# A change to a kernel

A Trainium2 kernel in raw Bass. Each change is traced through the code before it is run; then its result is given, and at the end why.

## The inputs

From the reference program:

~~~python
D_MODEL = 1024
BATCH = 1
SEQ = 1024
DEPTH = 1
GRID_W = 64
CTX_LEN = 256
EPS = 1e-6
ROPE_THETA = 10000.0
Q_BLOCK = 128
BRANCH_WIDTH = D_MODEL // 2
N_BRANCH = 3
DA_HEADS = 4
DA_V_DIM = BRANCH_WIDTH // DA_HEADS
DA_QK_DIM = DA_V_DIM // 2
POOL_WINDOWS = (2, 4, 8, 16)
POOL_GROUPS = 4
POOL_GROUP = BRANCH_WIDTH // POOL_GROUPS
WA_HEAD_DIM = 64
WA_HEADS = BRANCH_WIDTH // WA_HEAD_DIM
WA_KV_HEADS = 2
WA_GROUP = WA_HEADS // WA_KV_HEADS
WA_WINDOW = 128
WA_BLOCK = 128
D_FF = ((8 * D_MODEL + 3 * 256 - 1) // (3 * 256)) * 256
IN_SPLITS = (
    DA_HEADS * 2 * DA_QK_DIM,
    DA_HEADS * 2 * DA_QK_DIM,
    DA_HEADS * DA_V_DIM,
    BRANCH_WIDTH,
    WA_HEADS * WA_HEAD_DIM,
    WA_KV_HEADS * WA_HEAD_DIM,
    WA_KV_HEADS * WA_HEAD_DIM,
    N_BRANCH * D_MODEL,
)
kernel_name = 'hybrid_diffattn_pool_swa_adaln_block'
_drawn_inputs = setup_inputs
def setup_inputs(seed: int = 0) -> dict:
    key = jax.random.key(seed)
    ks = jax.random.split(key, 17)
    def nrm(k, shape, s):
        return jax.random.normal(k, shape, jnp.float32) * s
    return {
        'x': nrm(ks[0], (BATCH, SEQ, D_MODEL), 1.0),
        'c': nrm(ks[1], (BATCH, D_MODEL), 1.0),
        'ctx': nrm(ks[2], (BATCH, CTX_LEN, D_MODEL), 1.0),
        'c_ctx': nrm(ks[3], (D_MODEL,), 1.0),
        'w_ada': nrm(ks[4], (DEPTH, D_MODEL, 6 * D_MODEL), 0.5 * D_MODEL ** -0.5),
        'b_ada': nrm(ks[5], (DEPTH, 6 * D_MODEL), 0.02),
        'norm_g': 1.0 + nrm(ks[6], (DEPTH, 4, D_MODEL), 0.02),
        'w_in': nrm(ks[7], (DEPTH, D_MODEL, IN_WIDTH), D_MODEL ** -0.5),
        'da_lambda': nrm(ks[8], (DEPTH, 4, DA_QK_DIM), 0.1),
        'da_subln_g': 1.0 + nrm(ks[9], (DEPTH, DA_V_DIM), 0.02),
        'pool_w': nrm(ks[10], (DEPTH, POOL_GROUPS, POOL_GROUP, POOL_GROUP), POOL_GROUP ** -0.5),
        'pool_scale': 1.0 + nrm(ks[11], (DEPTH, BRANCH_WIDTH), 0.02),
        'wa_sink': nrm(ks[12], (DEPTH, WA_HEADS), 0.5),
        'w_branch': nrm(ks[13], (DEPTH, N_BRANCH, BRANCH_WIDTH, D_MODEL), BRANCH_WIDTH ** -0.5),
        'w_out': nrm(ks[14], (DEPTH, D_MODEL, D_MODEL), D_MODEL ** -0.5),
        'w_ffn_in': nrm(ks[15], (DEPTH, D_MODEL, 2 * D_FF), D_MODEL ** -0.5),
        'w_ffn_out': nrm(ks[16], (DEPTH, D_FF, D_MODEL), D_FF ** -0.5),
    }
def setup_inputs(seed=0):
    import zlib
    import numpy as np
    out = dict(_drawn_inputs(seed))
    spreads = {}
    factors = {'norm_g': 4.145, 'da_lambda': 5.024, 'da_subln_g': 8.0, 'pool_scale': 8.0, 'wa_sink': 8.0}
    for name, (base, spread) in spreads.items():
        noise = np.random.default_rng([zlib.crc32(name.encode()), seed]).standard_normal(out[name].shape)
        drawn = base * np.exp(spread * noise) if base else spread * noise
        out[name] = jnp.asarray(drawn.astype(out[name].dtype))
    for name, factor in factors.items():
        out[name] = (out[name] * factor).astype(out[name].dtype)
    return out
~~~

## The kernel

This version passes the check below. Parts that the changes do not touch are left out, as marked.

~~~python
import math
from contextlib import ExitStack
import numpy as np
import concourse.bass as bass
from concourse import mybir
F32 = mybir.dt.float32
F32R = mybir.dt.float32r
BF16 = mybir.dt.bfloat16
ALU = mybir.AluOpType
ACT = mybir.ActivationFunctionType
AX = mybir.AxisListType
P = 128
D = 1024
SEQ = 1024
CTX = 256
TOK = SEQ + CTX
KC = D // P
TL = SEQ // P
TT = TOK // P
HALF = 512
NH = SEQ // HALF
# ... lines 22 to 31 left out
BC = BW // P
# ... lines 33 to 41 left out
def parts_product(pe, out, stat, mov, first, last, onto=False):
# ... lines 43 to 46 left out
class Chain:
    def __init__(self, eng, sem, base=0):
        self.eng, self.sem, self.base, self.n = eng, sem, base, 0
    def did(self, ins):
        ins.then_inc(self.sem, 1)
        self.n += 1
    def settle(self):
        self.eng.wait_ge(self.sem, self.base + self.n)
    def link(self, ins):
        self.did(ins)
        self.settle()
def wide_product(pe, outs, stat, movs, first, last):
    sh, sl = stat
    for out, (mh, ml) in zip(outs, movs):
        pe.matmul(out, sh, mh, start=first, stop=False)
        pe.matmul(out, sh, ml, start=False, stop=False)
    for out, (mh, ml) in zip(outs, movs):
        mm = pe.matmul(out, sl, mh, start=False, stop=last)
    return mm
def overlay(nc, skip, name, shape, dtype=F32, side="left"):
    with ExitStack() as held:
        if skip:
            held.enter_context(nc.sbuf_tensor(f"{name}_skip", [P, skip], F32, side=side))
        return held.enter_context(nc.sbuf_tensor(name, shape, dtype, side=side))
def mixer_in(nc, sem, block, banks, io, keep):
# ... lines 72 to 76 left out
    UN = [(c, k) for c in range(3) for k in range(KC)]
    CH = [range(0, 4), range(4, 8), range(8, 10)]
    PAIRS = "ggrgrururgrgr" + "g" * 7
    NP = len(PAIRS)
    order = {kind: [p for p in range(NP) if PAIRS[p] == kind] for kind in "gru"}
    before = lambda kinds, p: sum(PAIRS[i] in kinds for i in range(p))
    assert [len(order[k]) for k in "gru"] == [12, 6, 2]
    with ExitStack() as ctx:
        sb = lambda n, s, d=F32: ctx.enter_context(nc.sbuf_tensor(n, s, d))
# ... lines 86 to 100 left out
        ring = sb("ring", [P, PRODUCTS, 2, KH, P], F32R)
# ... lines 102 to 106 left out
        t1, u2 = keep["gate_row"][:, 0:HALF], keep["gate_row"][:, HALF:D]
        ctx_full = [keep["gate_row"][:, j * CTX:(j + 1) * CTX] for j in range(4)]
        kc_st = [ost[:, 2 + j, :].rearrange("p (a n) -> p a n", a=2) for j in range(2)]
        w_hi = [ring[:, i, 0, :, :] for i in range(PRODUCTS)]
        w_lo = [ring[:, i, 1, :, :] for i in range(PRODUCTS)]
# ... lines 112 to 127 left out
        LATE = [14, 15, 16, 17]
# ... lines 129 to 131 left out
        cond, econd, silu = sb("cond", [P, 2, KC]), sb("econd", [P, 2, KC]), sb("silu", [P, KC, 2])
# ... lines 133 to 136 left out
        rows = spare[0:2, 512:1024].rearrange("p (a n) -> p a n", a=2)
# ... lines 138 to 140 left out
        small_in, x_in = sem("in_small"), {c: sem(f"in_x{c}") for c in (1, 2)}
        cond_in = sem("in_cond")
# ... lines 143 to 145 left out
        sq_done, mean_ready, rs_ready, xn_ready = sem("in_sq"), sem("in_mean"), sem("in_rs"), sem("in_xn")
        turned, full_ready, hi_ready, dve = sem("in_turned"), sem("in_full"), sem("in_hi"), sem("in_dve")
# ... lines 148 to 157 left out
        s_ready, w_hi_ready, w_lo_ready, acc_done = sem("pr_s"), sem("pr_w_hi"), sem("pr_w_lo"), sem("pr_acc")
        t1_ready, p5_ready, z_ready, u2_ready = sem("pr_t1"), sem("pr_p5"), sem("pr_z"), sem("pr_u2")
        c11, c12, c21, c22, sigmoids = sem("pr_c11"), sem("pr_c12"), sem("pr_c21"), sem("pr_c22"), sem("pr_sig")
# ... lines 161 to 418 left out
            def values(t):
                act.wait_ge(v_done, t + 1)
                if t >= 2:
                    act.wait_ge(v_out[t % 2], 16 * (t // 2))
                for n in range(2):
                    act.activation(v_st[t % 2][:, n * VW:(n + 1) * VW], banks[2 * (t % 2) + n][:, 0:VW], ACT.Copy).then_inc(v_copied, 1)
# ... lines 425 to 595 left out
            def weight_lo(p, i):
                pool.wait_ge(w_hi_ready, p * PRODUCTS + i + 1)
                pool.tensor_tensor(w_lo[i], source(p, i), w_hi[i].bitcast(F32), ALU.subtract).then_inc(w_lo_ready, 1)
# ... lines 599 to 877 left out
    for part, a in ((0, 0), (1, HD)):
# ... lines 879 to 888 left out
    for dst, a, part in ((k_st, 0, 0), (k_st, HD, 1), (k_sw, 0, 1), (k_sw, HD, 0)):
# ... lines 890 to 892 left out
        for part, a in ((0, 0), (1, HD)):
            src = io["qk"][8 + 2 * kv + n, part].rearrange("(s d) n -> d s n", d=HD)
            sp.dma_start(qs[n][a:a + HD, :, 0:SEQ].bitcast(F32), src[:, :, 0:SEQ]).then_inc(landed, 16)
def diff(nc, sem, block, banks, io, keep):
    psum, ident, neg_lam, o, ss = keep["psum"], keep["ident"], keep["neg_lam"], keep["o"], keep["o_ss"]
    TILES = DA_HEADS * TL
    LAG_TURN, LAG_AV = 2, 3
    COLS = [(0, HALF), (HALF, HALF), (2 * HALF, TOK - 2 * HALF)]
    with ExitStack() as ctx:
        sb = lambda n, s, d=F32: ctx.enter_context(nc.sbuf_tensor(n, s, d))
# ... lines 903 to 916 left out
        WW = SEQ + 2 * PAD
        G, PIECES, RING_P = len(POOL_WINDOWS), 2 * KC, 3
# ... lines 919 to 922 left out
        stage_in = sem("da_stage_in")
        u_in, u_used, piece_used, pool_step = sem("da_u_in"), sem("da_u_used"), sem("da_piece_used"), sem("da_pool")
        piece_in = [sem(f"da_piece_in{j}") for j in range(RING_P)]
        head_in = [keep["head0_in"], sem("da_head_in1")]
        products_end, last = keep["products"], keep["last_reads"]
        sc_done, neg_ready, exp_done = ([sem(f"da_{n}{s}") for s in range(2)] for n in ("sc", "neg", "exp"))
        a_ready, av_done, o_ready, sq_done, dve = sem("da_a"), sem("da_av"), sem("da_o"), sem("da_sq"), sem("da_dve")
# ... lines 930 to 936 stand in the diff
        STEPS = TILES + LAG_AV
        def slot(i, what):
            n = 3 * (i - LAG_TURN) + RING.index(what)
            return n % 2, n // 2
        @block.sync
        def _(sp):
            def load_piece(n):
                if n >= RING_P:
                    sp.wait_ge(piece_used, n - RING_P + 1)
# ... lines 946 to 948 left out
            for done in ("c22", "c12", "c21"):
                sp.wait_ge(last[done], last["pairs"])
# ... lines 951 to 956 stand in the diff
                        sp.wait_ge(*out)
                if g:
                    sp.wait_ge(u_used, g)
                sp.dma_start(upad[:, PAD:PAD + SEQ], io["u"][g]).then_inc(u_in, 16)
                sp.dma_start(inv[:], io["inv_count"][g:g + 1, :].to_broadcast([P, SEQ])).then_inc(u_in, 16)
# ... lines 962 to 982 left out
        def _(pool):
# ... lines 984 to 987 left out
            for g, w in enumerate(POOL_WINDOWS):
                pool.wait_ge(u_in, 32 * (g + 1))
                src, width, step, i = upad, WW, 1, 0
                while step < w:
                    dst = win[i]
                    ch.link(pool.tensor_tensor(dst[:, 0:width - step], src[:, 0:width - step], src[:, step:width], ALU.add))
                    src, width, step, i = dst, width - step, 2 * step, 1 - i
                other = win[i]
                ch.link(pool.tensor_tensor(other[:, 0:SEQ], src[:, PAD - w // 2:PAD - w // 2 + SEQ], inv[:], ALU.mult))
                ch.link(pool.tensor_tensor(other[:, 0:SEQ], other[:, 0:SEQ], upad[:, PAD:PAD + SEQ], ALU.subtract))
                pool.sem_inc(u_used, 1)
                ch.link(pool.tensor_copy(pooled_hi[:, g, :], other[:, 0:SEQ]))
                ch.link(pool.tensor_tensor(pooled_lo[:, g, :], other[:, 0:SEQ], pooled_hi[:, g, :].bitcast(F32), ALU.subtract))
            silu_x = keep["silu_x"]
            pool.wait_ge(*keep["last_gate"])
# ... lines 1003 to 1008 stand in the diff
                pool.tensor_tensor(out, piece[:, 0, :], piece[:, 1, :], ALU.add).then_inc(piece_used, 1)
        @block.tensor
        def _(pe):
            def use(i, what):
                b, used = slot(i, what)
                pe.wait_ge(free[b], used + 1)
                return b, banks[6 + b]
# ... lines 1016 to 1159 left out
    for tile, a, part in ((dst[0], 0, 0), (dst[0], HD, 1), (dst[1], 0, 1), (dst[1], HD, 0)):
        sp.dma_start(tile[a:a + HD].bitcast(F32), k[part, kv * HD:(kv + 1) * HD, first:first + w]).then_inc(landed, 16)
def window(nc, sem, block, banks, io, keep):
    psum, ident, y_hi, y_lo = keep["psum"], keep["ident"], keep["y_hi"], keep["y_lo"]
    o_da, ss, sub_g = keep["o"], keep["o_ss"], keep["sub_g"]
    KU = 2 * TL
    UN = WA_KV * KU
    BAND = 3 * P
    KEYS = CTX + BAND
    GROUPS = 2 * BC
# ... lines 1170 to 1172 left out
    with ExitStack() as ctx:
        sb = lambda n, s, d=F32: ctx.enter_context(nc.sbuf_tensor(n, s, d))
# ... lines 1175 to 1185 left out
        (pw_hi, pw_lo), pw = keep["pw"], keep["wa_pw"]
        row_in_sb = [keep["rows"][:, n, :] for n in range(4)]
# ... lines 1188 to 1193 stand in the diff
        pool_step = sem("wa_pool")
        pw_ready, pooled_ready, late_ready, late_out = sem("wa_pw"), sem("wa_pooled"), sem("wa_late"), sem("wa_late_out")
        ss_ready, root_ready, rms_ready, on_ready, ya_hi_ready = (
            sem(f"wa_{n}") for n in ("ss", "root", "rms", "on", "ya_hi"))
        sc_done, neg_ready, exp_done = ([sem(f"wa_{n}{s}") for s in range(2)] for n in ("sc", "neg", "exp"))
        es_in_ready, es_ready, o_ready, yc_hi_ready, dve = (sem(f"wa_{n}") for n in ("es_in", "es", "o", "yc_hi", "dve"))
        turned, free = ([sem(f"wa_{n}{b}") for b in range(4)] for n in ("turned", "free"))
        def at(u):
            kv, rest = divmod(u, KU)
# ... lines 1203 to 1205 left out
            return [0, 1] + [2 + b for b in range(max(blk - 1, 0), min(blk + 2, TL))]
        def squares(u):
# ... lines 1208 to 1213 stand in the diff
                ring["av", i - 2, 0] = len(ring)
            if 0 <= i - 1 < UN:
                for part in range(len(squares(i - 1))):
# ... lines 1217 to 1222 stand in the diff
            if i in DA_STEPS:
                ring["da", DA_STEPS.index(i), 0] = len(ring)
            if i in POOL_STEPS:
                ring["pool", POOL_STEPS.index(i), 0] = len(ring)
# ... lines 1227 to 1232 stand in the diff
        def _(sp):
            def load_v(kv, landed):
# ... lines 1235 to 1240 stand in the diff
            for i in range(2):
                sp.dma_start(row_in_sb[2 * i], io["b_ada"][0:1, (2 + 3 * i) * D:(3 + 3 * i) * D].to_broadcast([P, D])).then_inc(rows_in, 16)
                sp.dma_start(row_in_sb[2 * i + 1], io["norm_g"][1 + 2 * i:2 + 2 * i, :].to_broadcast([P, D])).then_inc(rows_in, 16)
            sp.wait_ge(*att["late"])
            for n in range(2):
                for part, a in ((0, 0), (1, HD)):
                    src = io["qk"][10 + n, part].rearrange("(s d) n -> d s n", d=HD)
                    for s, y in enumerate((y_hi, y_lo)):
                        sp.dma_start(y[2][a:a + HD, 2 + n, :].bitcast(F32), src[:, s, 0:SEQ]).then_inc(q1_in, 16)
# ... lines 1250 to 1264 left out
        def _(pe):
            def use(what, u, part=0):
                b, used = slot(what, u, part)
                pe.wait_ge(free[b], used + 1)
                return b, banks[4 + b]
# ... lines 1270 to 1330 left out
            def pool_product(g):
                b, bank = use("pool", g)
# ... lines 1333 to 1335 left out
                parts_product(pe, bank, weight, (y_part(y_hi, 1, g), y_part(y_lo, 1, g)), True, True).then_inc(turned[b], 1)
            def row_sum(n):
                if n == 0:
                    pe.wait_ge(ones_ready, 1)
# ... lines 1340 to 1354 stand in the diff
                if i in DA_STEPS:
# ... lines 1356 to 1361 stand in the diff
                keys = len(tiles_of(u)) * P
                act.wait_ge(neg_ready[s], u + 1)
                act.wait_ge(sc_done[s], u + 1)
                if u >= 2:
                    b, used = slot("turn", u - 2, len(squares(u - 2)) - 1)
                    act.wait_ge(turned[b], used + 1)
                act.activation(e[u % 2][s][:, 0:keys], psum[:, 2 * s * HALF + CTX:2 * s * HALF + CTX + keys], ACT.Exp, scale=SCALE,
                               bias=neg_m[:, u % 2, s:s + 1], accum_out=sums[:, u % 2, s:s + 1]).then_inc(exp_done[s], 1)
# ... lines 1370 to 1372 left out
            def copy_out(u):
                b, used = slot("turn", u, 0)
# ... lines 1375 to 1377 left out
                act.activation(pt[u % 2][:, 0, 0:4, :], banks[4 + b].rearrange("p (k n) -> p k n", n=P), ACT.Copy)\
                   .then_inc(free[b], 1)
            def output_hi(u):
                kv, blk, pair = at(u)
                b, used = slot("out", u)
                act.wait_ge(turned[b], used + 1)
                act.activation(y_hi[2][:, kv * 2 + pair, blk * P:(blk + 1) * P], banks[4 + b][:, 0:P], ACT.Copy).then_inc(yc_hi_ready, 1)
            def row_copy(n):
# ... lines 1386 to 1391 stand in the diff
            def da_hi(g):
                b, used = slot("da", g)
                act.wait_ge(turned[b], used + 1)
                act.wait_ge(late_out, 16)
                act.activation(y_part(y_hi, 0, g), banks[4 + b], ACT.Copy, scale=sub_g[:, 0:1]).then_inc(ya_hi_ready, 1)
            def pool_hi(g):
# ... lines 1398 to 1403 stand in the diff
                act.sem_inc(exp_done[s], 1)
            act.wait_ge(*att["last_out"])
            for b in range(4):
                act.sem_inc(free[b], 1)
            for i in range(STEPS):
# ... lines 1409 to 1422 left out
                        row_copy(n)
                if i in DA_STEPS:
# ... lines 1425 to 1430 stand in the diff
            pool.memset(ones, 1.0).then_inc(ones_ready, 1)
            pool.wait_ge(rows_in, 64)
            ch = Chain(pool, pool_step)
            for i, out in enumerate((gate_row[:], late_row)):
# ... lines 1435 to 1443 left out
            for g in range(GROUPS):
                if g >= 2:
# ... lines 1446 to 1451 stand in the diff
                kv, blk, pair = at(u)
                keys, head = len(tiles_of(u)) * P, kv * WA_GROUP + 2 * pair + s
# ... lines 1454 to 1487 left out
            def output_lo(u):
                kv, blk, pair = at(u)
                b, used = slot("out", u)
# ... lines 1491 to 1493 left out
            def da_lo(g):
                b, used = slot("da", g)
                v.wait_ge(ya_hi_ready, g + 1)
                v.scalar_tensor_tensor(out=y_part(y_lo, 0, g), in0=banks[4 + b], scalar=sub_g[:, 0:1],
                                       in1=y_part(y_hi, 0, g).bitcast(F32), op0=ALU.mult, op1=ALU.subtract).then_inc(free[b], 1)
            def pool_lo(g):
                b, used = slot("pool", g)
                v.wait_ge(pooled_ready, g + 1)
# ... lines 1502 to 1508 stand in the diff
                    sinks(i)
                if i == 3:
                    v.wait_ge(*att["squares"])
                    v.tensor_scalar(ss[:], ss[:], 1.0 / DA_V, EPS, ALU.mult, ALU.add).then_inc(ss_ready, 1)
# ... lines 1513 to 1528 left out
def split_runs(todo):
    runs = []
    for n, (s, k) in enumerate(todo):
        if runs and runs[-1][1] == s:
            runs[-1][3] += 1
# ... lines 1534 to 1543 stand in the diff
        w_hi = [sb(f"b_hi{j}", [P, 3, BC, P], F32R) for j in range(2)]
# ... lines 1545 to 1644 stand in the diff
    RAW = 4
    FH = TL // 2
    PRODUCTS = 7
    LAST = TL - 1
    stage = keep["stage"]
    with ExitStack() as ctx:
        sb = lambda n, s, d=F32: ctx.enter_context(nc.sbuf_tensor(n, s, d))
        w_in = keep["o_in"] + [sem(f"rs_w_in{j}") for j in (2, 3)]
        with ExitStack() as first:
            fb = lambda n, s, d=F32: first.enter_context(nc.sbuf_tensor(n, s, d))
            w_hi, w_lo = fb("o_hi", [P, KC, D], F32R), fb("o_lo", [P, KC, D], F32R)
# ... lines 1656 to 1660 left out
        w_raw = [w[:] for w in stage] + [xn[:], full[:].rearrange("p k q -> p (k q)")]
        x_in, x_out = ([sem(f"rs_{n}{j}") for j in range(2)] for n in ("x_in", "x_out"))
        w_hi_ready, w_lo_ready, m_hi_ready, m_lo_ready = (sem(f"rs_{n}") for n in ("w_hi", "w_lo", "m_hi", "m_lo"))
        acc_done, ss_ready, mean_ready, root_ready, taken = (sem(f"rs_{n}") for n in ("acc", "ss", "mean", "root", "taken"))
        x_ready, xn_ready, turned, full_ready, h_ready, sums_done, dve = (
            sem(f"rs_{n}") for n in ("x", "xn", "turned", "full", "h", "sums", "dve"))
# ... lines 1667 to 1674 left out
        i_in = keep["i_in"]
# ... lines 1676 to 1682 left out
        src = {T2: h2[:, 0:KH, 0:HALF], B22: h2[:, KH:KC, HALF:SEQ], T4: h2[:, KH:KC, 0:HALF]}
        t1, u2 = row[:, 0:HALF], row[:, HALF:SEQ]
        out = [h2[:, 2 * j:2 * j + 2, HALF:SEQ] for j in range(2)]
        fw_hi_ready, fw_lo_ready, s_ready, prod_done, t1_ready, p5_ready, z_ready, u2_ready, fx_ready, silu_ready, f_ready, fdve = (
            sem(f"fi_{n}") for n in ("w_hi", "w_lo", "s", "acc", "t1", "p5", "z", "u2", "x", "silu", "f", "dve"))
        w0_hi, w0_lo, prod0 = sem("fi_w0_hi"), sem("fi_w0_lo"), sem("fi_acc0")
# ... lines 1689 to 1712 left out
        def pairs(eng, step, own=1):
# ... lines 1714 to 1780 left out
            def product(i, q, ready=lambda k: None):
                mh, ml = MOVING[i]
                for k in range(KH):
                    ready(k)
                    mm = parts_product(pe, banks[4 * (q % 2) + BANK[i]], (f_hi[i][:, k, :], f_lo[i][:, k, :]),
                                       (mh[:, k, :], ml[:, k, :]), k == 0 and i not in ONTO, k == KH - 1, i in ONTO)
                return mm
# ... lines 1788 to 2007 left out
            def weight_lo(p, q, i):
                pool.wait_ge(fw_hi_ready, p * PRODUCTS + i + 1)
                pool.tensor_tensor(f_lo[i], source(q, i), f_hi[i].bitcast(F32), ALU.subtract).then_inc(fw_lo_ready, 1)
# ... lines 2011 to 2216 left out
def ffn_out_buffers(nc, sem, io, keep):
    with ExitStack() as ctx:
        sb = lambda n, s, d=F32: ctx.enter_context(nc.sbuf_tensor(n, s, d))
# ... lines 2220 to 2222 left out
        late = [[sb(f"u_{n}{j}", [P, w], F32R) for j in (2, 3)] for n, w in (("hi", D), ("lo", D), ("fhi", HALF), ("flo", HALF))]
    T_HI = KC * HALF
    first = [[overlay(nc, T_HI + D * (2 * j + n), f"u_{part}{j}", [P, D], F32R, "right") for j in range(2)]
             for n, part in enumerate(("hi", "lo"))]
# ... lines 2227 to 2231 left out
    w_raw, w_in = keep["stage"], keep["u_in"]
# ... lines 2233 to 2235 left out
        act.activation(b["w_hi"][k][:], w_raw[k][:], ACT.Copy).then_inc(b["w_hi_sem"], 1)
# ... lines 2237 to 2244 left out
        v.tensor_tensor(b["w_lo"][k][:], w_raw[k][:], b["w_hi"][k][:].bitcast(F32), ALU.subtract).then_inc(b["w_lo_sem"], 1)
# ... lines 2246 to 2253 left out
    psum, f_raw, f_in, w_raw, w_in = keep["psum"], keep["f_raw"], keep["f_in"], keep["stage"], keep["u_in"]
# ... lines 2255 to 2260 left out
        w_hi, w_lo, f_hi, f_lo, y, x, row, junk, ss = (b[n] for n in ("w_hi", "w_lo", "f_hi", "f_lo", "y", "x", "row", "junk", "ss"))
        before = keep["ffn"]
        x_in, row_in = [sem(f"fo_x_in{t}") for t in range(T)], sem("fo_row_in")
        w_hi_ready, w_lo_ready, f_hi_ready, f_lo_ready, acc_k = (b[n + "_sem"] for n in ("w_hi", "w_lo", "f_hi", "f_lo", "acc_k"))
        acc_done = sem("fo_acc")
        ss_ready, mean_ready, root_ready, y_ready, out_ready, stored, dve = (
            sem(f"fo_{n}") for n in ("ss", "mean", "root", "y", "out", "stored", "dve"))
        def halves(eng, step, between, own=False):
# ... lines 2269 to 2329 left out
            def tile(c, q, t, j):
                for n in range(NH):
                    mm = parts_product(pe, banks[2 * t + n],
                                       (f_hi[j][:, t * P:(t + 1) * P], f_lo[j][:, t * P:(t + 1) * P]),
                                       (w_hi[j][:, n * HALF:(n + 1) * HALF], w_lo[j][:, n * HALF:(n + 1) * HALF]),
                                       q == 0, q == FC - 1)
                return mm
# ... lines 2337 to 2423 left out
    rows = SEQ // GRID_W
# ... lines 2425 to 2454 left out
    w_br = a(np.asarray(w_branch)[0].reshape(3, BC, P, KC, P).transpose(3, 2, 0, 1, 4))
# ... lines 2456 to 2468 left out
def program(nc, io, upto=99):
    with ExitStack() as ctx:
        lasting = lambda name: ctx.enter_context(nc.semaphore(name))
        taken = []
        def sem(name):
            taken.append(nc.alloc_semaphore(name=name))
            return taken[-1]
        tensor = lambda stack, n, s, d=F32, side="left": stack.enter_context(nc.sbuf_tensor(n, s, d, side=side))
        psum = ctx.enter_context(nc.psum_tensor("psum", [P, 8 * HALF], F32))
        banks = [psum[:, i * HALF:(i + 1) * HALF] for i in range(8)]
        keep = {"psum": psum, "silu_x": tensor(ctx, "silu_x", [P, KC]), "ident": tensor(ctx, "ident", [P, P]),
                "neg_lam": tensor(ctx, "neg_lam", [P, 1]), "sub_g": tensor(ctx, "sub_g_sb", [P, 1]),
                "gate_row": tensor(ctx, "gate_row", [P, D]),
                "A2": tensor(ctx, "A2", [P, KC]), "B2": tensor(ctx, "B2", [P, KC])}
        attention = ctx.enter_context(ExitStack())
        ROOM = 2 * SEQ + 4 * TOK + TT * P
        keep["room"] = overlay(nc, 0, "room", [P, ROOM], F32, "right")
        keep["pw"] = [overlay(nc, skip, n, [P, 4, P], F32R, "right") for skip, n in ((0, "pool_w_hi"), (4 * P, "pool_w_lo"))]
# ... lines 2487 to 2492 stand in the diff
        keep["head0"] = keep["head0"][1:] + keep["head0"][:1]
        keep["head0_in"], keep["qk_in"] = lasting("da_head_in0"), lasting("wa_qk_in")
        both = ctx.enter_context(ExitStack())
        block = both.enter_context(nc.Block())
        with ExitStack() as first:
# ... lines 2498 to 2503 stand in the diff
        keep["o_ss"] = tensor(attention, "o_squares", [P, DA_HEADS * TL], F32, "right")
# ... lines 2505 to 2510 stand in the diff
        diff(nc, sem, block, banks, io, keep)
        if upto < 5:
            both.close()
            return
        keep["b_in"] = [lasting(f"b_in{j}") for j in range(2)]
        if True:
            keep["b_raw"] = [tensor(ys, f"b_raw{j}", [P, 3, BC, P]) for j in range(2)]
            for j, part in enumerate(("hi", "lo")):
                if j == 0:
                    keep["rows"] = overlay(nc, 0, "rows", [P, 4, D])
                    keep["early"] = overlay(nc, 4 * D, "early", [P, 2 * D])
                y0 = tensor(ys, f"y_{part}0", [P, BC, SEQ], F32R)
# ... lines 2523 to 2539 stand in the diff
                keep["b1_hi"] = tensor(h2, "b1_hi", [P, KC, HALF], F32R)
                keep["b1_lo"] = tensor(h2, "b1_lo", [P, KC, HALF], F32R)
# ... lines 2542 to 2557 left out
    io = {k: nc.dram_tensor(f"in_{k}", a.shape, mybir.dt.from_np(a.dtype), kind="ExternalInput").ap()
          for k, a in laid.items()}
    for k, shape in SCRATCH.items():
        io[k] = nc.dram_tensor(f"{k}_dram", shape, F32, kind="Internal").ap()
# ... lines 2562 to 2565 left out
~~~

## The check

Each version is built for the chip and then run in the instruction-level simulator with its race detector on. The run must end, and the outputs must be finite and agree with the reference within bounds. A version can fail by a data race, a semaphore race, a deadlock, NaN or inf, wrong values, a read of memory that it has not written, or a refusal by the build. The simulator fills memory that was never written with NaN and refuses most reads of bytes that still belong to an earlier tile. The race detector takes semaphore waits and drains, with what follows from them, as order. Queue order serves between TensorE's matmuls and transposes, except in the row-tile case below; on another engine it does not order a compute instruction's write after an earlier compute instruction's read, whatever the distance. It also counts as data races, when nothing orders them, two engines on one PSUM bank and 32-partition quadrant, reads included; two matmuls from different row tiles of one tiling mode into one bank and quadrant; and two Pool instructions in which different Q7 cores both read or both write the same 16 partitions, the cores being counted from each operand's start partition. A wait on an engine's compute instruction covers its earlier compute instructions. Most reads of SBUF or PSUM bytes last written under another tensor's name are refused, padding included.

## Change 1, to the kernel above

~~~diff
--- before.py
+++ after.py
@@ -930,7 +930,7 @@
         turned, free = ([sem(f"da_{n}{b}") for b in range(2)] for n in ("turned", "free"))
         const, const_in, const_ready = keep["wa_const"], keep["wa_const_in"], keep["wa_const_ready"]
         mask = keep["gate_row"][:, 0:3 * P]
-        keep["attention"] = {"products": (av_done, TILES), "late": (piece_used, PIECES), "squares": (sq_done, TILES + 1),
+        keep["attention"] = {"cleared": (piece_used, 7), "loaded": (stage_in, 32), "products": (av_done, TILES), "late": (piece_used, PIECES), "squares": (sq_done, TILES + 1),
                              "last_out": (o_ready, TILES), "exps": [[(exp_done[0], TILES + 1)], [(exp_done[1], TILES + 1)]]}
         RING = ("last", "low", "high")
         KEYS = {"low": range(0, 4), "high": range(4, 8), "last": range(8, TT)}
@@ -951,6 +951,8 @@
             for dst, src in ((mask, io["mask"]), (const["pscale"][:], io["pool_scaleT"]),
                              (const["sink"][:], io["wa_sink"].to_broadcast([P, WA_HEADS]))):
                 sp.dma_start(dst, src).then_inc(const_in, 16)
+            for dst, src in zip(keep["cond_small"], ("b_adaT", "norm_gT")):
+                sp.dma_start(dst, io[src]).then_inc(keep["cond_in"], 16)
             for g in range(G):
                 if g == 0:
                     for out in keep["u_out"]:
@@ -1003,6 +1005,9 @@
             for n in range(PIECES):
                 out, piece = keep["late_rows"][:, n * P:(n + 1) * P], late_w[n % RING_P]
                 pool.wait_ge(piece_in[n % RING_P], 16 * (n // RING_P + 1))
+                if n == 6:
+                    pool.wait_ge(av_done, 2 * TL)
+                    nc.clear_and_free_semaphores(keep["past"])
                 ch.link(pool.tensor_tensor(piece[:], piece[:], silu_x[:].unsqueeze(2).to_broadcast([P, KC, P]), ALU.mult))
                 for k in (4, 2):
                     ch.link(pool.tensor_tensor(piece[:, 0:k, :], piece[:, 0:k, :], piece[:, k:2 * k, :], ALU.add))
@@ -1188,6 +1193,12 @@
         late_row, ones = keep["early"][:, 0:D], keep["early"][:, D:D + P]
         late_rows, gate_row = keep["late_rows"], keep["gate_row"]
         const_ready, const_in, att = keep["wa_const_ready"], keep["wa_const_in"], keep["attention"]
+        one, (bias_t, norm_t, m2) = sb("one", [P, 1]), keep["cond_small"]
+        small_in = keep["cond_in"]
+        A2, B2 = keep["A2"], keep["B2"]
+        one_ready, cond_done = sem("wa_one"), sem("wa_cond")
+        passed = sem("wa_passed")
+        first = keep["merge_first"]
         qk_in, v_in, v1_in, rows_in, pw_in = keep["qk_in"], sem("wa_v_in"), sem("wa_v1_in"), sem("wa_rows_in"), sem("wa_pw_in")
         q1_in, kc1_in, k1_in = sem("wa_q1_in"), sem("wa_kc1_in"), [sem(f"wa_k1_in{n}") for n in range(2)]
         ones_ready, sums_read = sem("wa_ones"), sem("wa_sums_read")
@@ -1208,6 +1219,7 @@
             todo = [(s, k) for s in range(2) for k in range(len(tiles_of(u)))]
             return [todo[n:n + 4] for n in range(0, len(todo), 4)]
         STEPS = UN + 3
+        COND_STEPS = (0, 1)
         ring = {}
         for i in range(STEPS):
             if 0 <= i - 2 < UN:
@@ -1217,6 +1229,9 @@
                     ring["turn", i - 1, part] = len(ring)
             if 0 <= i - 3 < UN:
                 ring["out", i - 3, 0] = len(ring)
+            for n in range(2):
+                if i == COND_STEPS[n]:
+                    ring["cond", n, 0] = len(ring)
             for n in range(4):
                 if i == ROW_STEPS[n]:
                     ring["row", n, 0] = len(ring)
@@ -1227,6 +1242,12 @@
         def slot(what, u, part=0):
             n = ring[what, u, part]
             return n % 4, n // 4
+        def last_use(b):
+            return free[b], max(n // 4 for n in ring.values() if n % 4 == b) + 2
+        def final(what, u):
+            b, used = slot(what, u)
+            return free[b], used + 2
+        keep["branches"] = {"rows": final("out", UN - 1), "ring": [last_use(b) for b in range(4)]}
         def y_part(part, branch, g):
             return part[branch][:, g // NH, g % NH * HALF:(g % NH + 1) * HALF]
         @block.sync
@@ -1235,6 +1256,8 @@
                 v = io["vals"][DA_HEADS].rearrange("t p (g d) -> g p t d", g=WA_KV)[kv]
                 sp.dma_start(val[kv][:, 2:TT, :], v[:, 0:TL, :]).then_inc(landed, 16)
                 sp.dma_start(val[kv][:, 0:2, :], v[:, TL:TT, :]).then_inc(landed, 16)
+            sp.wait_ge(*att["cleared"])
+            sp.sem_inc(passed, 1)
             load_v(0, v_in)
             for done in ("products", "last_out", "squares"):
                 sp.wait_ge(*att[done])
@@ -1340,15 +1363,36 @@
                     pe.wait_ge(*att["late"])
                 b, bank = use("row", n)
                 pe.matmul(bank, ones, late_rows[:, n * HALF:(n + 1) * HALF], start=True, stop=True).then_inc(turned[b], 1)
+            def cond_sums(part):
+                b, bank = use("cond", part)
+                if part == 0:
+                    pe.wait_ge(one_ready, 1)
+                    pe.wait_ge(*att["loaded"])
+                for n in range(KC):
+                    mm = pe.matmul(bank[:, n:n + 1], keep["stage"][part][:, n * P:(n + 1) * P], one[:], start=True, stop=True)
+                mm.then_inc(turned[b], 1)
+            pe.wait_ge(*att["cleared"])
+            pe.sem_inc(passed, 1)
             for i in range(STEPS):
                 if i < UN:
                     scores(i)
+                if i == UN + 1:
+                    for s in range(2):
+                        pe.wait_ge(exp_done[s], UN + 1)
+                    pe.wait_ge(*final("da", GROUPS - 1))
+                    first["product"](pe, 0)
+                if i == UN + 2:
+                    pe.wait_ge(*final("pool", GROUPS - 1))
+                    first["product"](pe, 1)
                 if 0 <= i - 2 < UN:
                     products(i - 2)
                 if 0 <= i - 1 < UN:
                     turn(i - 1)
                 if 0 <= i - 3 < UN:
                     out(i - 3)
+                for n in range(2):
+                    if i == COND_STEPS[n]:
+                        cond_sums(n)
                 for n in range(4):
                     if i == ROW_STEPS[n]:
                         row_sum(n)
@@ -1356,6 +1400,9 @@
                     turn_da(DA_STEPS.index(i))
                 if i in POOL_STEPS:
                     pool_product(POOL_STEPS.index(i))
+            for b in range(2):
+                pe.wait_ge(*last_use(b))
+            pe.wait_ge(*final("out", UN - 1))
         @block.scalar
         def _(act):
             def exp(u, s):
@@ -1386,6 +1433,8 @@
                 b, used = slot("row", n)
                 act.wait_ge(turned[b], used + 1)
                 out = (gate_row, late_row)[n // NH]
+                if n == 0:
+                    act.wait_ge(cond_done, 2)
                 act.activation(out[:, n % NH * HALF:(n % NH + 1) * HALF], banks[4 + b], ACT.Copy).then_inc(sums_read, 1)
                 act.wait_ge(sums_read, n + 1)
                 act.sem_inc(free[b], 1)
@@ -1398,6 +1447,8 @@
                 b, used = slot("pool", g)
                 act.wait_ge(turned[b], used + 1)
                 act.activation(y_part(y_hi, 1, g), banks[4 + b], ACT.Copy, scale=pscale[:, g // NH:g // NH + 1]).then_inc(pooled_ready, 1)
+            act.wait_ge(*att["cleared"])
+            act.sem_inc(passed, 1)
             for done in att["exps"]:
                 act.wait_ge(*done[0])
             for s in range(2):
@@ -1425,6 +1476,9 @@
                     da_hi(DA_STEPS.index(i))
                 if i in POOL_STEPS:
                     pool_hi(POOL_STEPS.index(i))
+                if i == UN:
+                    for n in range(3):
+                        first["act"](act, n)
         @block.gpsimd
         def _(pool):
             pool.wait_ge(*att["products"])
@@ -1446,6 +1500,8 @@
                     pool.wait_ge(ya_hi_ready, g - 1)
                 nc.gpsimd.tensor_tensor(on[g % 2][:], o_da[:, 4 * g:4 * g + 4, :],
                                         ss[:, 4 * g:4 * g + 4].unsqueeze(2).to_broadcast([P, 4, P]), ALU.mult).then_inc(on_ready, 1)
+            for n in range(3):
+                first["pool"](pool, n)
         @block.vector
         def _(v):
             def maximum(ch, u, s):
@@ -1502,7 +1558,22 @@
                 v.scalar_tensor_tensor(out=y_part(y_lo, 1, g), in0=banks[4 + b], scalar=pscale[:, g // NH:g // NH + 1],
                                        in1=y_part(y_hi, 1, g).bitcast(F32), op0=ALU.mult, op1=ALU.subtract).then_inc(free[b], 1)
             ch = Chain(v, dve)
+            v.wait_ge(*att["cleared"])
+            v.sem_inc(passed, 1)
+            v.memset(one[:], 1.0).then_inc(one_ready, 1)
             for i in range(STEPS):
+                if i - 1 in COND_STEPS:
+                    n = COND_STEPS.index(i - 1)
+                    b, used = slot("cond", n)
+                    v.wait_ge(small_in, 32)
+                    v.wait_ge(turned[b], used + 1)
+                    ins = v.tensor_tensor(m2[:, n * KC:(n + 1) * KC], banks[4 + b][:, 0:KC], bias_t[:, (3 + n) * KC:(4 + n) * KC], ALU.add)
+                    ins.then_inc(free[b], 1)
+                    v.wait_ge(free[b], used + 2)
+                if i - 1 == COND_STEPS[-1]:
+                    v.tensor_copy(B2[:], m2[:, 0:KC]).then_inc(cond_done, 1)
+                    v.scalar_tensor_tensor(out=A2[:], in0=m2[:, KC:2 * KC], scalar=1.0, in1=norm_t[:, 2, :], op0=ALU.add,
+                                           op1=ALU.mult).then_inc(cond_done, 1)
                 if i < UN:
                     maximum(ch, i, 0)
                     maximum(ch, i, 1)
@@ -1534,10 +1605,29 @@
         else:
             runs.append([n, s, k, 1])
     return runs
-def merge(nc, sem, banks, io, keep):
+def merge_first(nc, sem, banks, keep):
+    w0_hi, w0_lo = keep["w0_parts"]
+    y_hi, y_lo = keep["y_hi"], keep["y_lo"]
+    first = {"hi": sem("mg_w0_hi"), "lo": sem("mg_w0_lo"), "acc": sem("mg_acc")}
+    def product(pe, i):
+        pe.wait_ge(first["lo"], i + 1)
+        for k in range(BC):
+            mm = wide_product(pe, [banks[2 * i + n] for n in range(NH)], (w0_hi[:, i, k, :], w0_lo[:, i, k, :]),
+                              [(y_hi[i][:, k, n * HALF:(n + 1) * HALF], y_lo[i][:, k, n * HALF:(n + 1) * HALF])
+                               for n in range(NH)], k == 0, k == BC - 1)
+        mm.then_inc(first["acc"], 1)
+    def hi(act, i):
+        if i == 0:
+            act.wait_ge(keep["b_in"][0], 16)
+        act.activation(w0_hi[:, i], keep["b_raw"][0][:, i], ACT.Copy).then_inc(first["hi"], 1)
+    def lo(pool, i):
+        pool.wait_ge(first["hi"], i + 1)
+        pool.tensor_tensor(w0_lo[:, i], keep["b_raw"][0][:, i], w0_hi[:, i].bitcast(F32), ALU.subtract).then_inc(first["lo"], 1)
+    first["product"], first["act"], first["pool"] = product, hi, lo
+    keep["merge_first"] = first
+def merge(nc, sem, block, banks, io, keep):
     y_hi, y_lo, m = keep["y_hi"], keep["y_lo"], keep["m"]
-    psum = keep["psum"]
-    WN = 3 * BC * P
+    psum, first, done = keep["psum"], keep["merge_first"], keep["branches"]
     with ExitStack() as ctx:
         sb = lambda n, s, d=F32: ctx.enter_context(nc.sbuf_tensor(n, s, d))
         w_raw, w_in = keep["b_raw"], keep["b_in"]
@@ -1545,100 +1635,77 @@
         w_lo = [sb(f"b_lo{j}", [P, 3, BC, P], F32R) for j in range(2)]
         g = [sb(f"b_g{j}", [P, 3, SEQ]) for j in range(2)]
         tmp = sb("b_tmp", [P, SEQ])
-        one, bias_t, norm_t, m2 = sb("one", [P, 1]), sb("badaT", [P, 6 * KC]), sb("ngT", [P, 4, KC]), sb("m2", [P, 2 * KC])
-        A2, B2 = keep["A2"], keep["B2"]
-        small_in, one_ready, sums_done = sem("mg_small_in"), sem("mg_one"), sem("mg_sums")
         g_in = [sem(f"mg_g_in{j}") for j in range(2)]
-        w_hi_ready, w_lo_ready, acc_done, m_ready, taken, dve = (sem(f"mg_{n}") for n in
-                                                                ("w_hi", "w_lo", "acc", "m", "taken", "dve"))
+        w_hi_ready, w_lo_ready, m_ready, taken, dve = (sem(f"mg_{n}") for n in ("w_hi", "w_lo", "m", "taken", "dve"))
+        acc_done = first["acc"]
         gates = io["gates"].rearrange("i m p n -> m p i n")
-        TURNS = KC // 2
-        block = ctx.enter_context(nc.Block())
         @block.sync
         def _(sp):
-            sp.dma_start(bias_t[:], io["b_adaT"]).then_inc(small_in, 16)
-            sp.dma_start(norm_t[:], io["norm_gT"]).then_inc(small_in, 16)
+            for j in range(2):
+                sp.dma_start(keep["stage"][j][:], io["w_out"][j * P:(j + 1) * P, :]).then_inc(keep["o_in"][j], 16)
+            sp.wait_ge(*done["rows"])
             for j in range(2):
                 sp.dma_start(g[j][:], gates[j]).then_inc(g_in[j], 16)
-            with sp.Fori(0, TURNS - 1) as it:
-                for j in range(2):
-                    sp.wait_ge(w_lo_ready, it * 2 + j + 1)
-                    sp.wait_ge(m_ready, it * 2 + j + 1)
-                    sp.dma_start(w_raw[j][:], io["w_br"][it * 2 + j + 2]).then_inc(w_in[j], 16)
-                    sp.dma_start(g[j][:], gates[it * 2 + j + 2]).then_inc(g_in[j], 16)
-            for j in range(2):
-                sp.dma_start(keep["stage"][j][:], io["w_out"][j * P:(j + 1) * P, :]).then_inc(keep["o_in"][j], 16)
+            for t in range(2, KC):
+                j = t % 2
+                if t == 2:
+                    sp.wait_ge(first["lo"], 3)
+                else:
+                    sp.wait_ge(w_lo_ready, t - 2)
+                sp.dma_start(w_raw[j][:], io["w_br"][t]).then_inc(w_in[j], 16)
+                sp.wait_ge(m_ready, t - 1)
+                sp.dma_start(g[j][:], gates[t]).then_inc(g_in[j], 16)
         @block.tensor
         def _(pe):
-            def tile(t, j, phase):
-                pe.wait_ge(w_lo_ready, t + 1)
+            first["product"](pe, 2)
+            for t in range(1, KC):
+                pe.wait_ge(w_lo_ready, t)
                 for i in range(3):
-                    r = (3 * phase + i) % 4
-                    pe.wait_ge(taken, t * 3 + i + 1)
+                    n = 3 * t + i
+                    r = n % 4
+                    if n == 3:
+                        for b in (2, 3):
+                            pe.wait_ge(*done["ring"][b])
+                    else:
+                        pe.wait_ge(taken, n - 3)
                     for k in range(BC):
-                        mm = wide_product(pe, [banks[2 * r + n] for n in range(NH)],
-                                          (w_hi[j][:, i, k, :], w_lo[j][:, i, k, :]),
-                                          [(y_hi[i][:, k, n * HALF:(n + 1) * HALF], y_lo[i][:, k, n * HALF:(n + 1) * HALF])
-                                           for n in range(NH)], k == 0, k == BC - 1)
+                        mm = wide_product(pe, [banks[2 * r + h] for h in range(NH)],
+                                          (w_hi[t % 2][:, i, k, :], w_lo[t % 2][:, i, k, :]),
+                                          [(y_hi[i][:, k, h * HALF:(h + 1) * HALF], y_lo[i][:, k, h * HALF:(h + 1) * HALF])
+                                           for h in range(NH)], k == 0, k == BC - 1)
                     mm.then_inc(acc_done, 1)
-            pe.wait_ge(one_ready, 1)
-            for n in range(2 * KC):
-                mm = pe.matmul(banks[7][:, n:n + 1], keep["stage"][n // KC][:, n % KC * P:(n % KC + 1) * P], one[:], start=True, stop=True)
-            mm.then_inc(sums_done, 1)
-            with pe.Fori(0, TURNS // 2) as it:
-                for q in range(4):
-                    tile(it * 4 + q, q % 2, q)
         @block.scalar
         def _(act):
-            with act.Fori(0, TURNS) as it:
-                for j in range(2):
-                    act.wait_ge(w_in[j], it * 16 + 16)
-                    act.wait_ge(acc_done, (it * 2 + j) * 3 + 1)
-                    act.activation(w_hi[j][:], w_raw[j][:], ACT.Copy).then_inc(w_hi_ready, 1)
-        def weight_lo(eng, t, j):
-            eng.wait_ge(w_hi_ready, t + 1)
-            eng.tensor_tensor(w_lo[j][:], w_raw[j][:], w_hi[j][:].bitcast(F32), ALU.subtract).then_inc(w_lo_ready, 1)
+            act.wait_ge(*done["rows"])
+            for t in range(1, KC):
+                act.wait_ge(w_in[t % 2], 16 * (t // 2 + 1))
+                if t >= 3:
+                    act.wait_ge(acc_done, 3 * (t - 1))
+                act.activation(w_hi[t % 2][:], w_raw[t % 2][:], ACT.Copy).then_inc(w_hi_ready, 1)
         @block.gpsimd
         def _(pool):
-            pool.wait_ge(w_lo_ready, 2)
-            with pool.Fori(1, TURNS) as it:
-                for j in range(2):
-                    weight_lo(pool, it * 2 + j, j)
+            for t in range(1, KC):
+                pool.wait_ge(w_hi_ready, t)
+                pool.tensor_tensor(w_lo[t % 2][:], w_raw[t % 2][:], w_hi[t % 2][:].bitcast(F32), ALU.subtract).then_inc(w_lo_ready, 1)
         @block.vector
         def _(v):
-            v.memset(one[:], 1.0).then_inc(one_ready, 1)
-            v.sem_inc(taken, 3)
-            v.sem_inc(acc_done, 7)
-            for j in range(2):
-                weight_lo(v, j, j)
-            v.wait_ge(small_in, 32)
-            v.wait_ge(sums_done, 1)
             ch = Chain(v, dve)
-            ch.link(v.tensor_tensor(m2[:], banks[7][:, 0:2 * KC], bias_t[:, 3 * KC:5 * KC], ALU.add))
-            v.sem_inc(taken, 1)
-            ch.did(v.tensor_copy(B2[:], m2[:, 0:KC]))
-            ch.link(v.scalar_tensor_tensor(out=A2[:], in0=m2[:, KC:2 * KC], scalar=1.0, in1=norm_t[:, 2, :], op0=ALU.add,
-                                           op1=ALU.mult))
-            OWN, SETUP = 4, ch.n
-            with v.Fori(0, TURNS // 2) as it:
-                ch = Chain(v, dve, it * OWN + SETUP)
-                for q in range(4):
-                    t = it * 4 + q
-                    out = m[:, t, :]
-                    v.wait_ge(g_in[q % 2], (it * 2 + q // 2) * 16 + 16)
-                    for i in range(3):
-                        r = (3 * q + i) % 4
-                        v.wait_ge(acc_done, t * 3 + i + 8)
-                        ins = v.tensor_tensor(out if i == 0 else tmp[:], psum[:, 2 * r * HALF:2 * (r + 1) * HALF],
-                                              g[q % 2][:, i, :], ALU.mult)
-                        ins.then_inc(taken, 1)
-                        v.wait_ge(taken, t * 3 + i + 5)
-                        if i == 1:
-                            ch.link(v.tensor_tensor(out, out, tmp[:], ALU.add))
-                        if i == 2:
-                            v.tensor_tensor(out, out, tmp[:], ALU.add).then_inc(m_ready, 1)
-                            v.wait_ge(m_ready, t + 1)
-                assert ch.n == OWN
+            for t in range(KC):
+                out = m[:, t, :]
+                v.wait_ge(g_in[t % 2], 16 * (t // 2 + 1))
+                for i in range(3):
+                    n = 3 * t + i
+                    r = n % 4
+                    v.wait_ge(acc_done, n + 1)
+                    ins = v.tensor_tensor(out if i == 0 else tmp[:], psum[:, 2 * r * HALF:2 * (r + 1) * HALF],
+                                          g[t % 2][:, i, :], ALU.mult)
+                    ins.then_inc(taken, 1)
+                    v.wait_ge(taken, n + 1)
+                    if i == 1:
+                        ch.link(v.tensor_tensor(out, out, tmp[:], ALU.add))
+                    if i == 2:
+                        v.tensor_tensor(out, out, tmp[:], ALU.add).then_inc(m_ready, 1)
+                        v.wait_ge(m_ready, t + 1)
 def residual_ffn_in(nc, sem, block, banks, io, keep):
     psum, ident, m, h2, b1_hi, b1_lo = (keep[n] for n in ("psum", "ident", "m", "h2", "b1_hi", "b1_lo"))
     A2, B2, row = keep["A2"], keep["B2"], keep["gate_row"]
@@ -2487,6 +2554,8 @@
         keep["wa_kc1"] = overlay(nc, ROOM, "wa_kc1", [P, 2, CTX], F32R, "right")
         keep["wa_val1"] = overlay(nc, ROOM + 2 * CTX, "wa_val1", [P, TT, HD], F32, "right")
         keep["wa_pw"] = overlay(nc, ROOM + 2 * CTX + TT * HD, "wa_pw", [P, 4, P], F32, "right")
+        keep["w0_parts"] = [overlay(nc, skip, f"b_{n}_first", [P, 3, BC, P], F32R, "right") for skip, n in ((0, "hi"), (3 * BC * P, "lo"))]
+        keep["m"] = overlay(nc, 0, "m", [P, KC, SEQ], F32, "right")
         keep["head0"] = [tensor(attention, n, shape, d, "right")[:] for n, shape, d in
                          (("val0", [P, TT, P], F32), ("q_st0", [P, 2, SEQ], F32R), ("k_st0", [P, 2, TOK], F32R),
                           ("k_sw0", [P, 2, TOK], F32R))]
@@ -2498,6 +2567,10 @@
             keep["h_hi"] = tensor(first, "h_hi", [P, KC, TOK], F32R)
             keep["h_lo"] = tensor(first, "h_lo", [P, KC, TOK], F32R)
             mixer_in(nc, sem, block, banks, io, keep)
+        live = [keep["products"][0], keep["last_gate"][0]] + [out[0] for out in keep["gates_out"]] + \
+               [keep["last_reads"][n] for n in ("c11", "u2", "c12", "c21", "c22")]
+        keep["past"] = [s for s in taken if all(s is not other for other in live)]
+        taken[:] = [s for s in taken if all(s is not other for other in keep["past"])]
         keep["stage"] = [tensor(ctx, f"stage{j}", [P, D]) for j in range(2)]
         keep["late_rows"] = tensor(attention, "late_rows", [P, 2 * D], F32, "right")
         keep["o"] = tensor(attention, "o", [P, DA_HEADS * TL, P], F32, "right")
@@ -2505,6 +2578,10 @@
         keep["wa_const"] = {n: tensor(attention, f"wa_{n}", [P, w], d, "right") for n, w, d in
                             (("ident_r", P, F32R), ("mask_r", 3 * P, F32R), ("sink", WA_HEADS, F32), ("nsink", WA_HEADS, F32),
                              ("pscale", BC, F32))}
+        rest = keep["gate_row"][:, HALF:]
+        keep["cond_small"] = [rest[:, 0:6 * KC], rest[:, 6 * KC:10 * KC].rearrange("p (a k) -> p a k", k=KC),
+                              rest[:, 10 * KC:12 * KC]]
+        keep["cond_in"] = sem("da_cond_in")
         keep["wa_const_in"], keep["wa_const_ready"] = sem("wa_const_in"), sem("wa_const")
         ys = ctx.enter_context(ExitStack())
         keep["y1"] = [tensor(ys, f"y_{part}1", [P, BC, SEQ], F32R) for part in ("hi", "lo")]
@@ -2523,17 +2600,17 @@
                 keep[f"y_{part}"] = [y0, keep["y1"][j]]
             for part in ("hi", "lo"):
                 keep[f"y_{part}"].append(tensor(ys, f"y_{part}2", [P, BC, SEQ], F32R))
+            merge_first(nc, sem, banks, keep)
             window(nc, sem, block, banks, io, keep)
+            keep["o_in"] = [lasting(f"o_in{j}") for j in range(2)]
+            attention.close()
+            merge(nc, sem, block, banks, io, keep)
+            ys.close()
             both.close()
             nc.clear_and_free_semaphores(taken)
             nc.all_engine_barrier()
-            for n in ("o_in", "i_in", "u_in"):
+            for n in ("i_in", "u_in"):
                 keep[n] = [sem(f"{n}{j}") for j in range(2)]
-            attention.close()
-            keep["m"] = overlay(nc, 0, "m", [P, KC, SEQ], F32, "right")
-            if upto >= 6:
-                merge(nc, sem, banks, io, keep)
-            ys.close()
             ffn_out_buffers(nc, sem, io, keep)
             with ExitStack() as h2:
                 keep["h2"] = tensor(h2, "h2", [P, KC, SEQ])
~~~

### Trace

1. Hunks in order.
 - `keep["attention"]` gains `cleared` = (piece_used, 7) and `loaded` = (stage_in, 32).
 - SP in diff loads two small tensors into `gate_row[:, 512:]` (48 + 32 columns; `m2` takes 16 more).
 - Pool at piece 6 waits `av_done` 16 and clears `past`.
 - Window gains `one`, a ring kind `cond` at steps 0 and 1, `passed`, `last_use`, `final` and `branches`.
 - PE, ACT and Pool do the first merge tile's weights and products 0 and 1 at the end of window. V makes A2 and B2.
 - `merge_first` is new. Merge is unrolled inside the shared block.
 - `program` overlays `w0_parts` and `m` at right offset 0, splits `taken`, and moves `o_in` and the closes.

2. The clear. Can a wait or increment on a `past` semaphore be unordered with it? Pool reaches n = 6 after `piece_in[0]` ≥ 48, which covers SP up to that load, and after `u_in`, whose DMA SP issued after its `u_out` waits. `av_done` ≥ 16 comes from PE, so PE's mixer part is behind it. PE's products depend on ACT exps (`exp_done`) and V maxima (`neg_ready`), and those stand behind the same engines' mixer parts. Semaphores still in use (`products`, `last_gate`, `gates_out`, five of `last_reads`) are in `live`. Mixer DMAs that end late are in left-out lines; the printed lines show none in `past`.

3. Reuse of freed numbers. Window and merge allocate after the free. SP, PE, ACT and V each begin window with `wait_ge(*att["cleared"])`, and `piece_used` 7 is posted by a Pool instruction behind the clear. Pool is behind its own clear. `sem_inc(passed, 1)` is never waited on. `past` leaves `taken`, so nothing is cleared twice.

4. Deadlock at n = 6? SP loads piece 9 after `piece_used` 7, which needs `av_done` 16, that is heads 0 and 1. A cycle would close if SP held head 1 or head 2 behind piece 9. The SP order there is left out; the printed lines show no such cycle.

5. Ring with cond. At i = 0: cond 0 is slot 0. At i = 1: turn(0) has 2 × 4 tiles in parts of 4, hence slots 1 and 2, and cond 1 is slot 3. PE issues turn, out, cond, row in the same order as the dictionary. For cond 0, `use` needs `free[0]` ≥ 1 (ACT's initial one); V adds one and waits for 2. The next user of that bank waits for 2. The counts agree.

6. Does V's new wait at i = 2 on cond 1 close a cycle through turn(0)? `maximum(ch, 2, ...)` already needs scores(2), which PE issues after all of its step 1, cond 1 included. Nothing in PE's step 1 could depend on V beyond that point. The new wait is therefore implied by an older one. At i = 1 the same holds for cond 0.

7. `gate_row` upper half. SP's writes follow `c22`, `c12` and `c21` at `pairs`. Mixer's `u2` view sits on those columns, and its consumers should be those sums. ACT's row_copy(1) later overwrites bias, norm and m2; row_copy(0) waits `cond_done` 2, posted after both last reads. All are views of one tensor name. V waits `small_in` 32, equal to two DMAs.

8. `one` is written by V right after `cleared`, with no wait for diff's end. Could it lie on a diff buffer still read by PE or Pool (pieces 7 to 15)? Its left address is above y0, y2 and b_raw: 64 + 12 KiB above diff's base, plus the left-out window tensors. Diff's own extent is in left-out lines too, so this remains open. It is the weakest place.

9. Products 0 and 1 on banks 0–3. At UN + 1 = 33 PE waits `exp_done[s]` ≥ 33 (1 + 32), so the scores are read; V's maxima precede through `neg_ready`. `final("da", 7)` covers `y[0]`; at 34 `final("pool", 7)` covers `y[1]`. Each waits on V, which itself waited on ACT. Product 2 uses banks 4 and 5 after `last_use(0)`, `last_use(1)` and the last out. n = 3 uses banks 6 and 7 after `ring[2]` and `ring[3]`. n = 4 waits `taken` 1, and n = 23 waits 20. These match four bank pairs.

10. `w0_parts`: hi is columns 0–1535, lo 1536–3071, over `pool_w_hi` and `pool_w_lo` (0–1023). ACT writes hi at the end of step 32, after its own `pool_hi` calls, which waited on `turned`. The values of POOL_STEPS are left out; PE's wait at 34 shows only that they lie below that. ACT also saw exp(31), hence scores(31). Pool writes lo after `hi`.

11. `m` overlaps `w0`: can V overwrite weights in use? On the right side `m[:, 5:8, :]` lies over lo and hi; `m[:, 0, :]` touches neither. V enters merge after output_lo(31), whose PE instruction is issued at step 34 after product 1, and matmuls finish in program order per the Trainium skill's TensorE page. Product 2 reads the last 512 columns of hi and of lo; V touches those for t = 7 and 6, after `acc_done` 22 and 19. Closed.

12. Merge's left buffers on window's. SP and ACT wait `done["rows"]`, V's last output_lo, which covers PE's out(31), ACT's output_hi and, through product 1, Pool's earlier work. V's first writes wait `g_in[0]`, issued behind that same value, so V's own write after read is ordered as well.

13. Merge loop. t = 2: SP waits `lo` 3, then `w_in[0]` goes to 32 and ACT waits 32. t = 3: SP waits `w_lo_ready` 1; ACT waits `acc_done` 6, the end of tile 1. t = 7: `w_lo_ready` 5, `m_ready` 6, `acc_done` 18. `g` for t = 2 waits `m_ready` 1. No cycle appears.

14. `stage` is overwritten by SP at merge's start with no wait of its own. PE read it in cond_sums; row_copy(0) waits `cond_done`, and late_row is finished after it. The SP wait for that store is left out, but `late_out` at 16 shows a DMA behind it. `gates` in DRAM are read without a block end; `gates_out` is consumed in unprinted lines.

15. Forecast. Counts, banks and overlays agree everywhere they can be followed. The riskiest closed access is V's write of `m` over `w0`, closed by output_lo(31) standing behind product 1. What remains is a possible data race at `one`, at stage or at gates, none shown by a printed line. A pass is the likelier result.

Verdict before the run: it passes the check (chance of passing: 66 in 100).

### Result

The version passed the check. It also gave the right result on a Trainium2 chip.

## Why change 1 passed

A near version failed with a data race:

~~~text
PsumBankConflict: PSUM bank conflict (core 0): DVE READ(psum) and the earlier PE WRITE(psum) both use PSUM bank 0, partitions 0-31, and nothing orders them: the earlier instruction is PE instruction #3590 and engine DVE is only synchronized with PE instructions through #3581.
Prior Instruction I-8676 :  PE Matmult out=[dt.float32@psum_set+3:[[4096, 128], [1, 1]]] in=[dt.float32@one_set:[[1, 128], [1, 1]], dt.float32@stage0_set+384:[[1024, 128], [1, 128]]] start_tensor_calc=True stop_tensor_calc=True tile_size=(128, 128) tile_position=(0, 0)  update:S[wa_cond]++1
[cut]
~~~

From that version to this one (the hunks that bear on the fault; 7 others are left out):

~~~diff
--- before.py
+++ after.py
@@ -1216,4 +1220,5 @@
             return [todo[n:n + 4] for n in range(0, len(todo), 4)]
         STEPS = UN + 3
+        COND_STEPS = (0, 1)
         ring = {}
         for i in range(STEPS):
@@ -1225,4 +1230,7 @@
             if 0 <= i - 3 < UN:
                 ring["out", i - 3, 0] = len(ring)
+            for n in range(2):
+                if i == COND_STEPS[n]:
+                    ring["cond", n, 0] = len(ring)
             for n in range(4):
                 if i == ROW_STEPS[n]:
@@ -1241,5 +1249,4 @@
             return free[b], used + 2
         keep["branches"] = {"rows": final("out", UN - 1), "ring": [last_use(b) for b in range(4)]}
-        COND_STEPS = range(4)
         def y_part(part, branch, g):
             return part[branch][:, g // NH, g % NH * HALF:(g % NH + 1) * HALF]
@@ -1359,17 +1365,16 @@
                 pe.matmul(bank, ones, late_rows[:, n * HALF:(n + 1) * HALF], start=True, stop=True).then_inc(turned[b], 1)
             def cond_sums(part):
+                b, bank = use("cond", part)
                 if part == 0:
                     pe.wait_ge(one_ready, 1)
                     pe.wait_ge(*att["loaded"])
-                for n in range(4 * part, 4 * part + 4):
-                    mm = pe.matmul(banks[0][:, n:n + 1], keep["stage"][n // KC][:, n % KC * P:(n % KC + 1) * P], one[:],
-                                   start=True, stop=True)
-                mm.then_inc(cond_done, 1)
+                for n in range(KC):
+                    mm = pe.matmul(bank[:, n:n + 1], keep["stage"][part][:, n * P:(n + 1) * P], one[:], start=True, stop=True)
+                mm.then_inc(turned[b], 1)
             pe.wait_ge(*att["cleared"])
+            pe.sem_inc(passed, 1)
             for i in range(STEPS):
                 if i < UN:
                     scores(i)
-                if i in COND_STEPS:
-                    cond_sums(i)
                 if i == UN + 1:
                     for s in range(2):
@@ -1386,4 +1391,7 @@
                 if 0 <= i - 3 < UN:
                     out(i - 3)
+                for n in range(2):
+                    if i == COND_STEPS[n]:
+                        cond_sums(n)
                 for n in range(4):
                     if i == ROW_STEPS[n]:
@@ -1549,14 +1560,19 @@
             ch = Chain(v, dve)
             v.wait_ge(*att["cleared"])
+            v.sem_inc(passed, 1)
             v.memset(one[:], 1.0).then_inc(one_ready, 1)
             for i in range(STEPS):
-                if i == 6:
+                if i - 1 in COND_STEPS:
+                    n = COND_STEPS.index(i - 1)
+                    b, used = slot("cond", n)
                     v.wait_ge(small_in, 32)
-                    v.wait_ge(cond_done, len(COND_STEPS))
-                    ch.link(v.tensor_tensor(m2[:], banks[0][:, 0:2 * KC], bias_t[:, 3 * KC:5 * KC], ALU.add))
-                    ch.did(v.tensor_copy(B2[:], m2[:, 0:KC]))
-                    ch.link(v.scalar_tensor_tensor(out=A2[:], in0=m2[:, KC:2 * KC], scalar=1.0, in1=norm_t[:, 2, :], op0=ALU.add,
-                                                   op1=ALU.mult))
-                    v.sem_inc(cond_done, 1)
+                    v.wait_ge(turned[b], used + 1)
+                    ins = v.tensor_tensor(m2[:, n * KC:(n + 1) * KC], banks[4 + b][:, 0:KC], bias_t[:, (3 + n) * KC:(4 + n) * KC], ALU.add)
+                    ins.then_inc(free[b], 1)
+                    v.wait_ge(free[b], used + 2)
+                if i - 1 == COND_STEPS[-1]:
+                    v.tensor_copy(B2[:], m2[:, 0:KC]).then_inc(cond_done, 1)
+                    v.scalar_tensor_tensor(out=A2[:], in0=m2[:, KC:2 * KC], scalar=1.0, in1=norm_t[:, 2, :], op0=ALU.add,
+                                           op1=ALU.mult).then_inc(cond_done, 1)
                 if i < UN:
                     maximum(ch, i, 0)
~~~

The place most easily broken is the PSUM bank that holds the modulation sums moved into `window`. In the near version `cond_sums` wrote `banks[0][:, n:n + 1]` straight after `scores(i)`. `exp` reads `psum[:, 2 * s * HALF + CTX:...]`, so for s = 0 the scores begin in that same bank, and other columns do not help. The message names PE #3590, writing `psum+3` from `stage0+384` (n = 3, the last sum of part 0), against a DVE read of bank 0. DVE was ordered only through PE #3581. The reader is likely `maximum`, which is ordered behind the scores but not behind the sums issued after them.

In this version `use("cond", part)` takes a ring slot. Cond 0 is ring entry 0, bank 4; cond 1 is entry 3, bank 7. PE waits `free[b]`, posts `turned[b]` on its last sum, V waits `turned[b]` before reading, and its add posts `free[b]`, for which the bank's next user waits. The ring dictionary and PE's issue order both place cond after out and before row.

The rule is in the message and the check: two engines on one bank and quadrant need an order. The Trainium skill's PSUM page says that the chip raises `PSUM_COLLISION` when two engines access one bank and quadrant at the same time. The near version's effect on a chip is not run.

The trace in hindsight. The forecast was right. Steps 5 and 6 decided it: the cond slots 0 and 3 with turn(0) on 1 and 2 between them, the `free[0]` counts 1 and 2, and V's wait on `turned` recount correctly. They test counts and deadlock, and never say that the sums stay out of the score banks 0–3, which is the risk the near version met; step 15 ranks `m` over `w0` above it. The pass settles, for the checker, the doubts left open on `one` (step 8), stage and gates (step 14), piece 9 (step 4) and the pool steps against `w0_hi` (step 10). Steps 2, 4, 7, 8, 10 and 14 rested on left-out lines; step 7's "should be those sums" is a guess.

To carry over. When small matmuls move into a phase that is already using PSUM, check for each one which other engine reads the same bank and quadrant, whatever the columns, and which semaphore covers the added matmuls themselves and not only the earlier ones.
